# A change to a kernel

A Trainium2 kernel in raw Bass. Each change is traced through the code before it is run; then its result is given, and at the end why.

## The inputs

From the reference program:

~~~python
D_MODEL = 1024
BATCH = 1
SEQ = 256
DEPTH = 2
DEC_BATCH = 8
DEC_SEQ = 4
PAST_LEN = 2048
PAGE_SIZE = 128
RET_HEADS = 8
RET_DK = 64
RET_DV = 128
GLA_HEADS = 4
GLA_DK = 128
GLA_DV = 256
GLA_GATE_RANK = 16
GLA_GATE_NORM = 16.0
RWKV_HEADS = 16
RWKV_HD = 64
RWKV_W = RWKV_HEADS * RWKV_HD
RWKV_DECAY_RANK = 64
RWKV_A_RANK = 64
RWKV_GATE_RANK = 128
RWKV_GN_EPS = 64e-5
D_FF = 2816
N_EXPERTS = 8
TOP_K = 2
N_BRANCH = 3
CHUNK = 64
ROPE_BASE = 10000.0
EPS = 1e-6
RET_PROJ = 2 * RET_HEADS * RET_DK + 2 * RET_HEADS * RET_DV
GLA_PROJ = 2 * GLA_HEADS * GLA_DK + 2 * GLA_HEADS * GLA_DV + GLA_GATE_RANK
RWKV_PROJ = 3 * RWKV_W + RWKV_DECAY_RANK + RWKV_A_RANK + RWKV_GATE_RANK
MERGE_COLS = N_BRANCH * D_MODEL
IN_COLS = RET_PROJ + GLA_PROJ + RWKV_PROJ + MERGE_COLS
kernel_name = 'hybrid_retention_rwkv7_gla_decoder_step'
~~~

The reference program's inputs, by name, type and shape:

~~~text
x_prompt: float32 [1, 256, 1024]
x_sample: float32 [8, 4, 1024]
state_ret: float32 [2, 8, 8, 64, 128]
state_gla: float32 [2, 8, 4, 128, 256]
state_rwkv: float32 [2, 8, 16, 64, 64]
state_shift: float32 [2, 8, 3328]
norm_mix: float32 [2, 1024]
norm_ffn: float32 [2, 1024]
w_in: float32 [2, 1024, 12560]
gla_gk_up: float32 [2, 16, 512]
gla_gk_bias: float32 [2, 512]
gla_norm_w: float32 [2, 256]
rwkv_mu: float32 [2, 3328]
rwkv_w0: float32 [2, 1024]
rwkv_w_up: float32 [2, 64, 1024]
rwkv_a0: float32 [2, 1024]
rwkv_a_up: float32 [2, 64, 1024]
rwkv_g_up: float32 [2, 128, 1024]
rwkv_kk_scale: float32 [2, 1024]
rwkv_ka: float32 [2, 1024]
rwkv_rk: float32 [2, 16, 64]
rwkv_ln_w: float32 [2, 1024]
rwkv_ln_b: float32 [2, 1024]
w_branch: float32 [2, 3, 1024, 1024]
w_out: float32 [2, 1024, 1024]
ffn_w1: float32 [1, 1024, 2816]
ffn_w3: float32 [1, 1024, 2816]
ffn_w2: float32 [1, 2816, 1024]
moe_router: float32 [1, 1024, 8]
moe_w1: float32 [1, 8, 1024, 2816]
moe_w3: float32 [1, 8, 1024, 2816]
moe_w2: float32 [1, 8, 2816, 1024]
norm_final: float32 [1024]
~~~

## The kernel

This version passes the check below. Parts that the changes do not touch are left out, as marked.

~~~python
from contextlib import ExitStack, contextmanager
import numpy as np
import concourse.bass as bass
from concourse import mybir
F32 = mybir.dt.float32
U32 = mybir.dt.uint32
U8 = mybir.dt.uint8
ALU = mybir.AluOpType
ACT = mybir.ActivationFunctionType
D = 1024
DEPTH = 2
NP = 256
NB, NT = 8, 4
NS = NB * NT
T = NP + NS
TILE = 128
PAST = 2048
KT = D // 128
# ... lines 19 to 26 left out
NE = 8
CAP = 88
FIXED = NE - 1
# ... lines 30 to 130 left out
class Signals:
    def __init__(self, nc, phase):
        self.nc, self.phase, self.sems = nc, phase, {}
    def __call__(self, name):
        if name not in self.sems:
            self.sems[name] = self.nc.alloc_semaphore(name=f"{self.phase}_{name}")
# ... lines 137 to 140 left out
        sig = Signals(nc, name)
        with nc.Block() as block:
            yield block, sig
def rep(ap, axis, n):
    shape = list(ap.shape)
    return ap.unsqueeze(axis).to_broadcast(shape[:axis] + [n] + shape[axis:])
def wide(ap, n):
    return ap.to_broadcast(list(ap.shape[:-1]) + [n])
def build(nc, xT_in, w_mix, w_lora, w_rank, w_gkup, vec_in, vecf_in, router_in, w_ff, s_ret, s_gla, s_rw,
# ... lines 150 to 152 left out
    xT = sb("xT", [128, KT, T])
# ... lines 154 to 169 left out
    psum = nc.alloc_psum_tensor("psum", [128, 8 * 512], F32)
    bank = [psum[:, 512 * i:512 * i + 512] for i in range(8)]
    def cst(name):
        o, n = TABLE_AT[name]
        return table[:, o:o + n]
    ident, ones, headones, eye64 = cst("ident"), cst("ones"), cst("headones"), cst("eye64")
# ... lines 176 to 191 left out
    def grant(eng, *sems, by=1):
        for sem in sems:
            eng.sem_inc(sem, by)
# ... lines 195 to 249 left out
        before = STREAM[p - 1][1] if p else 0
# ... lines 251 to 299 left out
    def retention(nc, block, sig, layer, projected):
# ... lines 301 to 335 left out
        def _(pe):
            pe.wait_ge(projected("bank_free"), 3 * RING)
            with pe.Fori(0, PAIRS) as i:
# ... lines 339 to 356 left out
                nc.tensor.transpose(B[4][0:NS, 256:384], kr[:, SAMPLE], ident).then_inc(sig("kT"), 1)
# ... lines 358 to 453 left out
        def _(dve):
            grant(dve, sig("y"))
            with dve.Fori(0, PAIRS) as i:
# ... lines 457 to 460 left out
                nc.vector.tensor_tensor(c2[:, 1, :], B[1][:, 0:T], cst("ksin"), ALU.mult).then_inc(sig("cs"), 1)
# ... lines 462 to 480 left out
                nc.vector.tensor_tensor(kseq[0:NS], rep(ktokS[0:NS].rearrange("p h d -> p (h d)"), 1, NB),
                                        wide(cst("inseq")[0:NS].unsqueeze(2), 128), ALU.mult).then_inc(sig("kseq"), 1)
# ... lines 483 to 499 left out
    def gated_linear(nc, block, sig, layer, retained):
# ... lines 501 to 557 left out
        def _(pe):
# ... lines 559 to 577 left out
            def square_sum(i):
                pe.wait_ge(sig("o"), 2 * i + 2)
                pe.wait_ge(sig("stS"), NB * i + NB)
                for h in range(2):
                    last = mm(B[2][:, 0:T], ones, osq[:, h, :], start=(h == 0), stop=(h == 1))
                last.then_inc(sig("ss"), 1)
            def values_to_tokens(i):
                if i:
                    pe.wait_ge(sig("ln"), i)
                for t in range(2):
                    for h in range(2):
                        transpose(B[2][:, 256 * t + 128 * h:][:, 0:128], v(i, h)[:, 128 * t:128 * t + 128], ident)
                for h in range(2):
                    for r in range(4):
                        last = mm(B[3][NS * r:NS * r + NS, 128 * h:128 * h + 128], v(i, h)[:, SAMPLE], ident,
                                  start=True, stop=True)
                last.then_inc(sig("vT"), 1)
            def keys_to_tokens(i):
                pe.wait_ge(sig("kend"), i + 1)
                for t in range(3):
                    last = transpose(B[4][:, 128 * t:128 * t + 128], kend[:, 128 * t:128 * t + 128], ident)
# ... lines 599 to 604 left out
            def output(i, h):
# ... lines 606 to 612 left out
                mm(ob[:, SAMPLE], vtokS[0:NS, f], attS[0:NS, :], start=True, stop=False)
# ... lines 614 to 620 left out
            def sample_states(i):
                pe.wait_ge(sig("kseq"), i + 1)
                pe.wait_ge(sig("fin"), i + 1)
                for n in range(2):
                    for r in range(4):
                        rows = slice(NS * r, NS * r + NS)
# ... lines 627 to 630 left out
            for i in range(GLA_H):
                for L in range(NL):
                    scores(i, L)
                    rw(4)
                    if L == 1 and i:
                        square_sum(i - 1)
# ... lines 637 to 648 left out
            square_sum(GLA_H - 1)
        @block.scalar
        def _(act):
# ... lines 652 to 692 left out
            grant(act, sig("row"), by=2)
# ... lines 694 to 721 left out
        def _(dve):
# ... lines 723 to 738 left out
            def scale_keys(i):
# ... lines 740 to 743 left out
                tt(copies(kend[:, NP:]), rep(k(i)[:, SAMPLE], 1, 4), rep(fend[:, SAMPLE], 1, 4),
# ... lines 745 to 751 left out
            def take(i, L):
# ... lines 753 to 755 left out
                if L == 0:
# ... lines 757 to 760 left out
                    tt(attS[0:NS], ps[0:NS, 256:288], ident[0:NS, 0:NS], ALU.mult)
                    tt(att, both, rep(ident, 1, 2), ALU.mult).then_inc(sig("att"), 1)
                else:
                    dve.wait_ge(sig("att"), NL * i + L)
                    mask = level_mask(LEVELS[L - 1])
                    if LEVELS[L - 1] <= 2:
                        pred(attS[0:NS], mask[0:NS, 0:NS], ps[0:NS, 256:288])
                    pred(att, rep(mask, 1, 2), both).then_inc(sig("att"), 1)
# ... lines 769 to 775 left out
            def sequence_keys(i):
                dve.wait_ge(sig("ktok"), i + 1)
                tt(kseq, rep(ktokS, 1, 2), wide(cst("inseq4").unsqueeze(2), 128), ALU.mult).then_inc(sig("kseq"), 1)
# ... lines 779 to 801 left out
            grant(dve, sig("mixed"), sig("step"), by=2)
# ... lines 803 to 836 left out
    def rwkv(nc, block, sig, layer):
# ... lines 838 to 863 left out
        P1, P2, W, XX, P3, E = bank[0:6]
        LORA_W, LORA_A, LORA_G = P1, P2, P3
        SIDE_BANK = bank[6], bank[7]
# ... lines 867 to 870 left out
        TILES = (0, 0), (1, 1), (0, 1), (1, 0)
        nlev = len(LEVELS64) - 1
        keep64 = cst("keep64")
# ... lines 874 to 914 left out
        def _(pe):
# ... lines 916 to 940 left out
            def scores(i):
# ... lines 942 to 947 left out
                for n, src in enumerate((bt, kt)):
                    for cp in range(2):
                        for h, r in TILES:
# ... lines 951 to 954 left out
            def scores_rest(i):
# ... lines 956 to 960 left out
                for cp in range(2):
                    for h, r in TILES:
# ... lines 963 to 965 left out
                for h, g in TILES:
                    mm(half(BY_HEAD2[h], g)[:, 2 * CH:2 * CH + GT], half(at_rt, h)[:, 0, window(g)],
                       half(bt, h)[:, group(g)], start=True, stop=True)
                for h, g in TILES:
                    mm(half(BY_HEAD2[h], g)[:, 3 * CH:3 * CH + 2 * GT].rearrange("p (m s) -> p m s", m=2),
                       half(bt, h)[:, window(g)], half(at_rt, h)[:, :, group(g)], start=True, stop=True)
                for h, g in TILES:
                    mm(half(BY_HEAD2[h], g)[:, 3 * CH + 2 * GT:3 * CH + 3 * GT], half(kt, h)[:, window(g)],
                       half(at_rt, h)[:, 0, group(g)], start=True, stop=True)
                for h, g in TILES:
                    last = mm(half(BY_HEAD2[h], g)[:, 3 * CH + 3 * GT:4 * CH], half(kt, h)[:, window(g, NS)],
                              half(at_rt, h)[:, 1, group(g)], start=True, stop=True)
                last.then_inc(sig("X_init_ps"), 1)
            def to_tokens(out, name, *sources):
                for n, src in enumerate(sources):
                    last = nc.tensor.transpose(out[:, 128 * n:128 * n + 128], src, ident)
# ... lines 982 to 1025 left out
            def right_side(i):
# ... lines 1027 to 1041 left out
                for b in range(NB // 2):
                    for h, g in TILES:
# ... lines 1044 to 1046 left out
            def key_value(i):
# ... lines 1048 to 1051 left out
                for cp in range(2):
                    for r, h in TILES:
# ... lines 1054 to 1066 left out
            def carry(i):
# ... lines 1068 to 1073 left out
                for cp in range(2):
                    for r, h in TILES:
# ... lines 1076 to 1078 left out
            def output_early(i):
                for cp in range(2):
                    for r, h in TILES:
                        mm(unit(half(OUT[r], h), 2 * cp + r), half(vtok, r)[:, 2 * cp + h], half(PkPr, r)[:, 2 * cp + h, 1],
                           start=(cp == 0), stop=False)
                for cp in range(2):
                    for r, h in TILES:
# ... lines 1086 to 1088 left out
                for g, h in TILES:
# ... lines 1090 to 1095 left out
            def sample_state(i):
                pe.wait_ge(sig("Q"), i + 1)
                pe.wait_ge(sig("seq"), i + 1)
                for b in range(NB // 2):
                    for g, h in TILES:
# ... lines 1101 to 1184 left out
        def _(act):
            cp = ACT.Copy
            def ac(out, in_, func, **kw):
                return nc.scalar.activation(out, in_, func, **kw)
# ... lines 1189 to 1197 left out
            def gates(i):
# ... lines 1199 to 1204 left out
                nc.scalar.preload_act_table_set("natural_log_exp_and_others")
# ... lines 1206 to 1284 left out
        def _(dve):
            tt, stt, ts = nc.vector.tensor_tensor, nc.vector.scalar_tensor_tensor, nc.vector.tensor_scalar
            pred, copy = nc.vector.copy_predicated, nc.vector.tensor_copy
            def then(ins, name, n):
                ins.then_inc(sig(name), 1)
                dve.wait_ge(sig(name), n)
# ... lines 1291 to 1326 left out
            def to_chunk_end(i):
                dve.wait_ge(sig("eend"), i + 1)
                for n, (src, dst) in enumerate(((bt, bh), (kt, kh))):
                    tt(chunks(dst), chunks(src), wide(eend[:, 0:4].unsqueeze(2), CH), ALU.mult)
                    last = tt(bk[:, :, NS * n:NS * n + GT].rearrange("p g (b t) -> p g b t", t=NT),
# ... lines 1332 to 1334 left out
            def decayed_states(i):
# ... lines 1336 to 1341 left out
                tt(dgm, rep(eye64, 1, 3), wide(edec[i % 2][:, 1:4].unsqueeze(2), CH), ALU.mult).then_inc(sig("dgm"), 1)
# ... lines 1343 to 1347 left out
            def clear_inverse(i):
                copy(X, rep(eye64, 1, 6))
                copy(XT, rep(eye64, 1, 6)).then_inc(sig("eye"), 1)
            def start_inverse(i):
                dve.wait_ge(sig("X_init_ps"), i + 1)
                dve.wait_ge(sig("eye"), i + 1)
                pred(by_head(X), rep(first_mask, 2, 2), SCORES2[:, :, 0:3 * CH].rearrange("p h (c s) -> p c h s", c=3))
                copy(AT[:, 4:6, 0:GT], SCORES2[:, :, 3 * CH:3 * CH + GT]).then_inc(sig("X"), 1)
                pred(Po, rep(sample_mask[3], 1, 2), SCORES2[:, :, 3 * CH + GT:3 * CH + 2 * GT]).then_inc(sig("Po"), 1)
                pred(XT[:, 4:6, 0:GT], rep(sample_mask[0], 1, 2), SCORES2[:, :, 3 * CH:3 * CH + GT])
                pred(Pk[:, :, 0:GT], rep(sample_mask[2], 1, 2), SCORES2[:, :, 3 * CH + 2 * GT:3 * CH + 3 * GT])
                dve.wait_ge(sig("Po"), i + 1)
                pred(Po, rep(sample_mask[4], 1, 2), SCORES2[:, :, 3 * CH + 3 * GT:4 * CH]).then_inc(sig("Ps"), 1)
                dve.wait_ge(sig("AT"), i + 1)
                pred(by_head(XT[:, 0:4]), rep(rep(mask64(1), 1, 2), 1, 2), score_units(0, 0)).then_inc(sig("XT"), 1)
            def mask_scores(i):
                tt(by_head(bPb[:, :, 1]), score_units(0, 1), rep(rep(cst("causal64"), 1, 2), 1, 2), ALU.mult)
                tt(PkPr.rearrange("p (c h) m s -> p c h (m s)", h=2),
                   SCORES[:, :, 2 * 128:4 * 128].rearrange("p h (c x) -> p c h x", c=2),
                   rep(rep(cst("strict_causal64"), 1, 2), 1, 2), ALU.mult).then_inc(sig("Pk"), 1)
            def level(i, n):
                dve.wait_ge(sig("X_ps"), i * nlev + n + 1)
                if n == 0:
                    pred(XT[:, 4:6, 0:GT], rep(sample_mask[1], 1, 2), u(W[:, 6 * CH:8 * CH], 2)[:, :, 0:GT])
                if n < nlev - 1:
                    pred(X[:, 0:4], rep(mask64(LEVELS64[n + 1], True), 1, 4), u(XX[:, 0:NP], 4))
                pred(XT[:, 0:4], rep(mask64(LEVELS64[n + 1]), 1, 4), u(XX[:, NP:2 * NP], 4)).then_inc(sig("X"), 1)
            def sequence_keys(i):
                dve.wait_ge(sig("ktok"), i + 1)
                tt(bkseq.rearrange("p b h s -> p b (h s)"), rep(ktok[:, 4:6].rearrange("p h s -> p (h s)"), 1, NB // 2),
                   wide(cst("ingroup").unsqueeze(2), 2 * CH), ALU.mult).then_inc(sig("seq"), 1)
# ... lines 1379 to 1431 left out
            copy(Po, rep(eye64[:, GT:2 * GT], 1, 2)).then_inc(sig("padded"), 1)
            dve.wait_ge(sig("padded"), 1)
            then(copy(Pk[:, :, NS:NS + GT], rep(eye64[:, 0:GT], 1, 2)), "padded", 2)
# ... lines 1435 to 1490 left out
    def mix_out(nc, block, sig, layer, delta):
# ... lines 1492 to 1495 left out
        SUM, OUT, DOWN, LG = bank[7], bank[4:7], bank[4:6], bank[0]
# ... lines 1497 to 1515 left out
        def _(pe):
            def logits(k):
# ... lines 1518 to 1520 left out
                last = nc.tensor.matmul(LG[0:NE, 0:T], router[:, k, :], xT[:, k, :], start=(k == 0), stop=(k == KT - 1))
                if k == KT - 1:
                    last.then_inc(sig("logits"), 1)
            for n in range(2 * RING):
# ... lines 1525 to 1529 left out
                for k in range(KT):
                    if n == 1:
                        pe.wait_ge(delta("y"), k + 1)
                    mm = nc.tensor.matmul(bank[n % 4][:, 0:T], ring[:, n % RING, k, :], x[k], start=(k == 0),
# ... lines 1534 to 1548 left out
            nc.tensor.matmul(SUM[:, 0:T], ones, sqacc, start=True, stop=False)
            if not dense:
                logits(5)
            pe.wait_ge(sig("square"), KT)
            nc.tensor.matmul(SUM[:, 0:T], ones, sq[:, 1, :], start=False, stop=True).then_inc(sig("sum"), 1)
# ... lines 1554 to 1556 left out
            if dense:
                for n in range(UP_SLABS):
# ... lines 1559 to 1562 left out
                    for k in range(KT):
                        if n == 0:
                            pe.wait_ge(sig("normed"), k + 1)
                        mm = nc.tensor.matmul(bank[n % 4][:, 0:T], ring[:, n % RING, k, :], hT[:, k, :],
                                              start=(k == 0), stop=(k == KT - 1))
                    mm.then_inc(slab_done, 1)
                for m in range(KT):
                    if m >= 2:
                        pe.wait_ge(sig("mixed"), KT + m - 1)
                    for c in range(3):
# ... lines 1573 to 1576 left out
                        slab_products(pe, j % RING, DOWN[m % 2][:, 0:T], hid, n=6 if c == 2 else KT, k0=KT * c, last=FT)
        @block.scalar
        def _(act):
            ac = nc.scalar.activation
            def square(n):
                act.wait_ge(sig("mixed"), n + 1)
                if n % KT >= 2:
                    act.wait_ge(sig("summed"), n - 1 - n // KT)
                ac(sq[:, n % 2, :], xT[:, n % KT, :], ACT.Square).then_inc(sig("square"), 1)
            for m in range(KT):
# ... lines 1587 to 1589 left out
                ac(gate[:, m % 2, :], bank[2 * m % 4][:, 0:T], ACT.Sigmoid).then_inc(sig("gate"), 1)
            nc.scalar.preload_act_table_set("natural_log_exp_and_others")
            for k in range(KT):
                square(k)
            act.wait_ge(sig("sum"), 1)
            ac(lnv, SUM[:, 0:T], ACT.Ln, scale=1.0 / D, bias=eps).then_inc(sig("lnv"), 1)
            act.wait_ge(sig("lnv"), 1)
            ac(rs, lnv, ACT.Exp, scale=-0.5).then_inc(sig("rs"), 1)
            if dense:
                for f in range(FT):
# ... lines 1600 to 1602 left out
                    ac(act1[:, f % 2, :], bank[2 * f % 4][:, 0:T], ACT.Silu).then_inc(sig("silu"), 1)
                for k in range(KT):
                    square(KT + k)
        @block.vector
        def _(dve):
            tt, stt = nc.vector.tensor_tensor, nc.vector.scalar_tensor_tensor
            def add_slab(n, src):
                tt(xT[:, n % KT, :], xT[:, n % KT, :], src, ALU.add).then_inc(sig("mixed"), 1)
            def add_square(n):
                dve.wait_ge(sig("square"), n + 1)
# ... lines 1613 to 1617 left out
            if not dense:
                tt(router[:, :, :], router[:, :, :], wide(vec[:, V_FFN:V_FFN + KT].unsqueeze(2), NE),
                   ALU.mult).then_inc(sig("router"), 1)
            for m in range(KT):
# ... lines 1622 to 1624 left out
                tt(part[:, m % 2, :], bank[n % 4][:, 0:T], gate[:, m % 2, :], ALU.mult).then_inc(sig("part"), 1)
# ... lines 1626 to 1632 left out
            if dense:
                dve.wait_ge(sig("rs"), 1)
                for k in range(KT):
                    stt(out=hT[:, k, :], in0=xT[:, k, :], scalar=vec[:, V_FFN + k:V_FFN + k + 1], in1=rs, op0=ALU.mult,
                        op1=ALU.mult).then_inc(sig("normed"), 1)
                for f in range(FT):
# ... lines 1639 to 1641 left out
                    tt(hid[:, f, :], bank[n % 4][:, 0:T], act1[:, f % 2, :], ALU.mult).then_inc(sig("product"), 1)
                for m in range(KT):
                    dve.wait_ge(slab_done, FF0 + UP_SLABS + 3 * m + 3)
                    add_slab(KT + m, DOWN[m % 2][:, 0:T])
# ... lines 1646 to 1648 left out
        return rs
    def experts(nc, block, sig, layer, merge, rs):
        w = Work()
        w.at = 8 * T
        htok, htok2 = w(2, D), w(2, 128)
# ... lines 1654 to 1660 stand in the diff
        before, ctlf = w(MAXP, NE), w(MAXP + 1)
        pick = w(2, 3, CAP)
        gather, gated = w(3, CAP), w(3, CAP)
        scatter = w(T)
        hg, hid = w(KT, CAP), w(FT, CAP)
        act1, oT, otok = w(2, CAP), w(2, CAP), w(2, 128)
        lnv = w(T)
        sq = hid.rearrange("p f c -> p (f c)")[:, 0:4 * T].rearrange("p (n t) -> p n t", n=4)
        down_ring = proj[:, :, :].rearrange("p n t -> p (n t)")[:, 0:6 * D].rearrange("p (s k n) -> p s k n", s=6, k=KT)
# ... lines 1670 to 1676 stand in the diff
        def passes(eng):
            eng.wait_ge(sig("ctl"), 1)
            return eng.value_load(ctl[0:1, MAXP:MAXP + 1], min_val=1, max_val=MAXP)
        def count(p, per, k):
            i, done = p
            return i * per + (done * per + k)
# ... lines 1683 to 1685 left out
        def _(sp):
            def freed_up(p, n):
                if n >= RING:
                    return count(p, FF_SLABS, FF0 + n - RING + 1)
                return count(p, FF_SLABS, FF0 - FF_SLABS + max(range(n, UP_SLABS, RING)) + 1)
            def load_up(p, e, n):
                load_ff_slab(sp, e, n, n % RING, freed_up(p, n))
            def load_down(p, e, d):
                if d >= DRING:
                    sp.wait_ge(slab_done, count(p, FF_SLABS, FF0 + UP_SLABS + d - DRING + 1))
                else:
                    sp.wait_ge(slab_done, count(p, FF_SLABS, FF0 - DRING + d + 1))
# ... lines 1698 to 1710 left out
            with sp.Fori(0, rest) as i:
                e = sp.value_load(ctl[0:1, bass.ds(i, 1)], min_val=0, max_val=NE)
                following = sp.value_load(ctl[0:1, bass.ds(i + 1, 1)], min_val=0, max_val=NE)
# ... lines 1714 to 1734 left out
        def _(pe):
            mm = nc.tensor.matmul
            def logits_to_tokens():
                pe.wait_ge(sig("lgn"), 1)
                for i in range(2):
                    nc.tensor.transpose(LT[:, NE * i:NE * i + NE], lgn[0:NE, 128 * i:128 * i + 128], ident[0:NE, 0:NE])
                for r in range(4):
                    mm(LT[NS * r:NS * r + NS, 2 * NE:3 * NE], lgn[0:NE, SAMPLE], ident[0:NE, 0:NE], start=True, stop=True)
                for i in range(2):
                    mm(LT[:, NE * (3 + i):NE * (4 + i)], rs[0:1, 128 * i:128 * i + 128], ones[0:1, 0:NE], start=True,
                       stop=True)
                for r in range(4):
                    last = mm(LT[NS * r:NS * r + NS, 5 * NE:6 * NE], rs[0:1, SAMPLE], ones[0:1, 0:NE], start=True,
                              stop=True)
                last.then_inc(sig("lt"), 1)
            def tokens(i):
                for k in range(KT):
                    last = nc.tensor.transpose(bank[2 + 2 * i + k // 4][:, 128 * (k % 4):128 * (k % 4) + 128],
                                               xT[:, k, 128 * i:128 * i + 128], ident)
                last.then_inc(sig("htok_ps"), 1)
            def sample_tokens():
                for k in range(KT):
                    r = k % 4
                    last = mm(bank[6][NS * r:NS * r + NS, 128 * (k // 4):128 * (k // 4) + 128], xT[:, k, SAMPLE], ident,
                              start=True, stop=True)
# ... lines 1760 to 1778 stand in the diff
            def gather_tokens(n):
                pe.wait_ge(sig("picked"), n)
                for j in range(2):
                    for r in range(4):
                        rows = slice(NS * r, NS * r + NS)
                        mm(HG[r][:, CAP * j:CAP * j + CAP], htok2[rows, j, :], gather[rows, 2, :], start=(j == 0), stop=False)
                for r in range(4):
                    for j in range(2):
                        k = 4 * j + r
                        for i in range(2):
                            for c in range(2):
                                last = mm(HG[r][64 * c:64 * c + 64, CAP * j:CAP * j + CAP],
# ... lines 1791 to 1793 left out
            def up(p, n, turn):
# ... lines 1795 to 1799 left out
                pe.wait_ge(sig("w3_free" if n % 2 else "w1_free"), turn * (RING // 2) + count(p, FT, n // 2 + 1))
                if n in (2, 3):
                    pe.wait_ge(sig("oT"), count(p, KT, n - 1))
                narrow_products(pe, s, bank[n % 4][:, 0:CAP], hg)
            def scatter_matrix(p):
                pe.wait_ge(sig("gated"), count(p, 1, 1))
                pe.wait_ge(sig("w3_free"), count(p, FT, FT + 1))
                for i, (a, n) in enumerate(TILES):
                    last = nc.tensor.transpose(SC[0:CAP, a:a + n], gated[0:n, i, :], ident[0:n, 0:n])
                last.then_inc(sig("scatter_ps"), 1)
            def down(p, t, m):
                i, done = p
                pe.wait_ge(sig("oT"), t * 2 + count(p, KT, m + 1))
                for c in range(3):
# ... lines 1814 to 1816 left out
                    for k in range(n):
                        for h in range(2):
                            last = mm(DOWN[m][64 * h:64 * h + 64, 0:CAP], down_ring[:, d, k, 64 * h:64 * h + 64],
                                      hid[:, KT * c + k, :], start=(KT * c + k == 0), stop=(KT * c + k == FT - 1))
                    last.then_inc(slab_done, 1)
            def add_up(p, t, m):
                if m == 0:
# ... lines 1824 to 1833 stand in the diff
                with pe.Fori(0, UP_SLABS // RING) as g:
                    for n in range(RING):
                        up(p, n, g)
# ... lines 1837 to 1851 stand in the diff
                last = mm(SUM[:, 0:T], ones, sq[:, k % 4, :], start=(k == 0), stop=(k == KT - 1))
                last.then_inc(sig("summed"), 1)
            logits_to_tokens()
            for i in range(2):
# ... lines 1856 to 1862 stand in the diff
            keep_busy(1, bank[3])
            with pe.Fori(0, FIXED) as i:
                expert((i, 0))
            rest = passes(pe)
# ... lines 1867 to 1883 stand in the diff
            ac, cp = nc.scalar.activation, ACT.Copy
            def silu(p, f):
                act.wait_ge(slab_done, count(p, FF_SLABS, FF0 + 2 * f + 1))
                if f == 0:
                    settle(act)
                act.wait_ge(sig("w3_free"), count(p, FT, f + 1))
                ac(act1[:, f % 2, :], bank[2 * f % 4][:, 0:CAP], ACT.Silu).then_inc(sig("w1_free"), 1)
            def take_down(p, m):
                act.wait_ge(slab_done, count(p, FF_SLABS, FF0 + UP_SLABS + 3 * m + 3))
                ac(oT[:, m % 2, :], DOWN[m % 2][:, 0:CAP], cp).then_inc(sig("oT"), 1)
            def take_scatter(p):
                act.wait_ge(sig("scatter_ps"), count(p, 1, 2))
                act.wait_ge(sig("sc_ps"), count(p, KT, 2))
# ... lines 1897 to 1918 stand in the diff
                    ac(htok[:, i, 512 * b:512 * b + 512], bank[2 + 2 * i + b], cp)
# ... lines 1920 to 1926 stand in the diff
                expert((i, 0))
            rest = passes(act)
# ... lines 1929 to 1943 stand in the diff
            act.wait_ge(sig("lnv"), 1)
            ac(lgn, lnv, ACT.Exp, scale=-0.5).then_inc(sig("rs"), 1)
        @block.vector
        def _(dve):
            tt, ts, stt = nc.vector.tensor_tensor, nc.vector.tensor_scalar, nc.vector.scalar_tensor_tensor
            copy, reduce = nc.vector.tensor_copy, nc.vector.tensor_reduce
            steps = [0]
            def then(ins):
                steps[0] += 1
                ins.then_inc(sig("route"), 1)
                dve.wait_ge(sig("route"), steps[0])
            def flat(x):
                return x.rearrange("p c i -> p (c i)")
# ... lines 1957 to 1962 stand in the diff
            dve.wait_ge(sig("lt"), 1)
            then(copy(lg, LT[:, 0:3 * NE].rearrange("p (i e) -> p i e", i=3)))
            for i in range(3):
                last = nc.vector.max(best[:, i, :], lg[:, i, :])
# ... lines 1967 to 1969 left out
            tt(ex, best[:, :, 1], best[:, :, 0], ALU.subtract).then_inc(sig("dif"), 1)
            dve.wait_ge(sig("dif"), 1)
            then(copy(idx, pick8))
            choice = idx[:, :, 0:2].rearrange("p i c -> p c i")
# ... lines 1974 to 1980 stand in the diff
            then(ts(over, RANK[:, 0:3 * NE].rearrange("p (i e) -> p i e", i=3), float(CAP), 1e6, ALU.is_ge, ALU.mult))
            then(tt(place_of, over, RANK[:, 0:3 * NE].rearrange("p (i e) -> p i e", i=3), ALU.add))
            for c in range(2):
                last = tt(placed[:, c], hot[:, c], place_of, ALU.mult)
            then(last)
            then(reduce(flat(slot), placed.rearrange("p c i e -> p (c i) e"), mybir.AxisListType.X, ALU.add))
            then(tt(slot, slot, base, ALU.add))
            copy(total, RANK[:, 3 * NE:4 * NE])
# ... lines 1989 to 1996 stand in the diff
                    dve.wait_ge(sig("hg_ps"), done + (r + 1))
                    last = tt(hg[:, r::4, :], HG[r][:, 0:2 * CAP].rearrange("p (j n) -> p j n", j=2),
                              column_of(vec[:, V_FFN + r:V_FFN + KT:4], CAP), ALU.mult)
                last.then_inc(sig("hg"), 1)
# ... lines 2001 to 2005 left out
            then(ts(npass, total, float(CAP), None, ALU.is_gt))
            for c in range(2, -(-T // CAP)):
                then(ts(more, total, float(CAP * c), None, ALU.is_gt))
                then(tt(npass, npass, more, ALU.add))
            then(nc.vector.tensor_tensor_scan(end, cst("ones")[:, 0:NE], npass, 0.0, ALU.mult, ALU.add))
            then(tt(first, end, npass, ALU.subtract))
            then(stt(out=first, in0=first, scalar=float(NE - 1), in1=cst("iota8"), op0=ALU.add, op1=ALU.subtract))
            then(ts(first, first, float(CAP), -1e6, ALU.mult, ALU.add))
            then(ts(over, over, 1e-6, 0.5, ALU.mult, ALU.is_gt))
            then(tt(over, over, rep(first, 1, 3), ALU.mult))
            for c in range(2):
                last = tt(more_of[:, c], hot[:, c], over, ALU.mult)
# ... lines 2018 to 2020 left out
            then(tt(before, rep(end, 1, MAXP), wide(cst("passno").unsqueeze(2), NE), ALU.is_le))
            then(reduce(ctlf[:, 0:MAXP], before, mybir.AxisListType.X, ALU.add))
            then(ts(ctlf[:, 0:MAXP], ctlf[:, 0:MAXP], 1.0, float(NE), ALU.add, ALU.min))
            then(ts(ctlf[:, MAXP:], end[:, NE - 1:], 1.0, None, ALU.add))
            copy(ctl[:, :], ctlf).then_inc(sig("ctl"), 1)
            def choose(p, f):
                if f == 2:
                    equal().then_inc(sig("pick"), 1)
                elif f == 3:
                    dve.wait_ge(sig("pick"), count(p, 5, 1))
                    tt(pick.rearrange("p c i n -> p (c i) n"), pick.rearrange("p c i n -> p (c i) n"),
                       column_of(flat(gate2), CAP), ALU.mult).then_inc(sig("pick"), 1)
                elif f == 4:
                    dve.wait_ge(sig("pick"), count(p, 5, 2))
                    dve.wait_ge(sig("scatter_ps"), count(p, 1, 1))
                    tt(gated, pick[:, 0], pick[:, 1], ALU.add).then_inc(sig("gated"), 1)
                elif f == 5:
                    ts(slot, slot, float(-CAP), None, ALU.add).then_inc(sig("pick"), 1)
                elif f == 6:
                    dve.wait_ge(sig("pick"), count(p, 5, 3))
                    equal().then_inc(sig("pick"), 1)
                elif f == 7:
                    dve.wait_ge(sig("pick"), count(p, 5, 4))
                    dve.wait_ge(sig("hg_ps"), count(p, 4, 4))
                    tt(gather, pick[:, 0], pick[:, 1], ALU.add).then_inc(sig("pick"), 1)
                elif f == 8:
                    dve.wait_ge(sig("pick"), count(p, 5, 5))
                    tt(gather, gather, column_of(weight, CAP), ALU.mult).then_inc(sig("picked"), 1)
# ... lines 2049 to 2055 stand in the diff
                    if f == 0:
                        settle(dve)
                    dve.wait_ge(sig("w1_free"), count(p, FT, f + 3))
                    tt(hid[:, f, :], bank[(2 * f + 1) % 4][:, 0:CAP], act1[:, f % 2, :],
                       ALU.mult).then_inc(sig("w3_free"), 1)
                    choose(p, f)
# ... lines 2062 to 2069 stand in the diff
            with dve.Fori(0, rest) as i:
                expert((i, FIXED))
            LAST = rest * KT + FIXED * KT
# ... lines 2073 to 2079 stand in the diff
                    op1=ALU.mult).then_inc(sig("normed"), 1)
    def project_in(nc, block, sig, layer):
        kept = Kept()
        w = Work()
        w.at = kept.end
# ... lines 2085 to 2089 left out
        SUM, GK, LORA = bank[7], bank[4], bank[5:7]
        Z = bank[4:8]
        first = layer == 0
        @block.sync
        def _(sp):
            if first:
                sp.dma_start(table[:, 0:FRONT], table_in[:, 0:FRONT]).then_inc(sig("front"), 16)
                for k in range(0, KT, 2):
                    sp.dma_start(xT[:, k:k + 2, :], xT_in[:, k:k + 2, :]).then_inc(sig(f"x{k}"), 16)
# ... lines 2099 to 2114 left out
        def _(pe):
# ... lines 2116 to 2119 left out
            mm(SUM[:, 0:T], ones, sqacc, start=True, stop=True).then_inc(sig("sum"), 1)
# ... lines 2121 to 2131 left out
            for n in range(3 * RING):
# ... lines 2133 to 2135 left out
                slab_products(pe, n % RING, bank[n % 4][:, 0:T], hT)
# ... lines 2137 to 2145 left out
        def _(act):
            ac, cp = nc.scalar.activation, ACT.Copy
            def evacuate(n, func=cp):
                act.wait_ge(slab_done, slabs_before(layer, S_RET) + n + 1)
                ac(proj[:, n, :], bank[n % 4][:, 0:T], func).then_inc(sig("bank_free"), 1)
            nc.scalar.preload_act_table_set("natural_log_exp_and_others")
            if first:
                for k in range(KT):
# ... lines 2154 to 2156 left out
                    ac(sq[:, k % 2, :], xT[:, k, :], ACT.Square).then_inc(sig("square"), 1)
            act.wait_ge(sig("sum"), 1)
            ac(lnv, SUM[:, 0:T], ACT.Ln, scale=1.0 / D, bias=eps).then_inc(sig("lnv"), 1)
# ... lines 2160 to 2188 left out
            nc.scalar.preload_act_table_set("natural_log_exp_and_others")
        @block.vector
        def _(dve):
# ... lines 2192 to 2196 left out
            if first:
                for k in range(KT):
                    dve.wait_ge(sig("square"), k + 1)
# ... lines 2200 to 2210 left out
            for k in range(KT):
                stt(out=hT[:, k, :], in0=xT[:, k, :], scalar=vec[:, V_MIX + k:V_MIX + k + 1], in1=rs, op0=ALU.mult,
# ... lines 2213 to 2226 left out
            for h in range(GLA_H):
                nc.vector.tensor_tensor_scan(kept.cum[:, h, :], cst("keep"), la[:, h, :], 0.0, ALU.mult, ALU.add)
# ... lines 2229 to 2243 left out
def kernel(**inputs):
# ... lines 2245 to 2292 left out
    toks = np.concatenate([a["x_prompt"][0], a["x_sample"].reshape(NS, D)])
    arrays = {
        "xT": toks.T.reshape(KT, 128, T).transpose(1, 0, 2),
        "w_mix": w_mix, "w_lora": w_lora, "w_rank": w_rank, "w_gkup": a["gla_gk_up"], "vec": vec,
        "vecf": feat(a["norm_final"]), "router": a["moe_router"][0].reshape(KT, 128, NE).transpose(1, 0, 2),
# ... lines 2298 to 2328 left out
~~~

## The check

Each version is built for the chip and then run in the instruction-level simulator with its race detector on. The run must end, and the outputs must be finite and agree with the reference within bounds. A version can fail by a data race, a semaphore race, a deadlock, NaN or inf, wrong values, a read of memory that it has not written, or a refusal by the build. The simulator fills memory that was never written with NaN and refuses most reads of bytes that still belong to an earlier tile. The race detector takes semaphore waits and drains, with what follows from them, as order. Queue order serves between TensorE's matmuls and transposes, except in the row-tile case below; on another engine it does not order a compute instruction's write after an earlier compute instruction's read, whatever the distance. It also counts as data races, when nothing orders them, two engines on one PSUM bank and 32-partition quadrant, reads included; two matmuls from different row tiles of one tiling mode into one bank and quadrant; and two Pool instructions in which different Q7 cores both read or both write the same 16 partitions, the cores being counted from each operand's start partition. A wait on an engine's compute instruction covers its earlier compute instructions. Most reads of SBUF or PSUM bytes last written under another tensor's name are refused, padding included.

## Change 1, to the kernel above

~~~diff
--- before.py
+++ after.py
@@ -1654,7 +1654,7 @@
         slot, base, gate2, weight = w(2, 3), w(2, 3), w(2, 3), w(3)
         lgn = w(T)
         lg, best, pick8 = w(3, NE), w(3, NE), w(3, NE).bitcast(U32)
-        idx, hot, member, place_of, over = w(3, NE), w(2, 3, NE), w(3, NE), w(3, NE), w(3, NE)
+        idx, hot, member, place_of, over = w(3, NE), w(2, 3, NE), w(5, NE), w(3, NE), w(3, NE)
         placed, more_of, extra = w(2, 3, NE), w(2, 3, NE), w(2, 3)
         ex, den = w(3), w(3)
         total, npass, more, end, first = w(NE), w(NE), w(NE), w(NE), w(NE)
@@ -1670,7 +1670,8 @@
         DRING = 6
         down_in = [sig(f"down_in{s}") for s in range(DRING)]
         LG, LT, RANK = bank[0], bank[1], bank[0][:, 0:4 * NE]
-        HG, SC, DOWN, OTOK, ADD, SUM = bank[4:8], bank[1], bank[2:4], bank[6], bank[7], bank[0]
+        HG, SC, DOWN, SUM = bank[4:8], bank[1], bank[2:4], bank[0]
+        OTOK, ADD = (bank[6], bank[4]), (bank[7], bank[5])
         FF0 = slabs_before(layer, len(STREAM))
         FREED = 4, 5, 6, 7, 0, 1, 2, 3
         TILES = ((0, 128), (128, 128), (256, 32))
@@ -1760,19 +1761,13 @@
                 last.then_inc(sig("htok_ps"), 1)
             def ranks():
                 pe.wait_ge(sig("member"), 1)
-                for i in range(3):
-                    o = RANK[:, NE * i:NE * i + NE]
-                    for j in range(i):
-                        mm(o, ones, member[:, j, :], start=(j == 0), stop=False)
-                    if i < 2:
-                        mm(o, cst("strict"), member[:, i, :], start=(i == 0), stop=True)
+                mm(RANK, cst("strict"), member[:, 0:4, :], start=True, stop=False)
+                mm(RANK[:, NE:4 * NE], ones, rep(member[:, 0, :], 1, 3), start=False, stop=False)
+                mm(RANK[:, 2 * NE:4 * NE], ones, rep(member[:, 1, :], 1, 2), start=False, stop=False)
                 for r in range(4):
-                    mm(RANK[NS * r:NS * r + NS, 2 * NE:3 * NE], cst("strict")[0:NS, 0:NS], member[0:NS, 2, :], start=False,
-                       stop=True)
-                for j in range(3):
-                    n = TILES[j][1]
-                    last = mm(RANK[:, 3 * NE:4 * NE], ones[0:n], member[0:n, j, :], start=(j == 0), stop=(j == 2))
-                last.then_inc(sig("rank"), 1)
+                    mm(RANK[NS * r:NS * r + NS, 2 * NE:3 * NE], cst("strict")[0:NS, 0:NS], member[0:NS, 4, :], start=False,
+                       stop=False)
+                mm(RANK[:, 3 * NE:4 * NE], ones[0:NS], member[0:NS, 4, :], start=False, stop=True).then_inc(sig("rank"), 1)
             def keep_busy(n, unused):
                 for k in range(n):
                     mm(unused[:, 0:T], ones, xT[:, k, :], start=True, stop=True)
@@ -1824,10 +1819,10 @@
                     pe.wait_ge(sig("hg"), count(p, 1, 2))
                 pe.wait_ge(sig("otok"), t * 2 + count(p, KT, m + 1))
                 pe.wait_ge(sig("added"), t * 2 + count(p, KT, m + 1))
-                mm(ADD[:, 0:T], otok[0:CAP, m % 2, :], scatter[0:CAP, :], start=True, stop=True).then_inc(sig("sc_ps"), 1)
+                mm(ADD[m][:, 0:T], otok[0:CAP, m, :], scatter[0:CAP, :], start=True, stop=True).then_inc(sig("sc_ps"), 1)
             def to_tokens(p, t, m):
-                pe.wait_ge(sig("oT"), t * 2 + count(p, KT, m + 2))
-                nc.tensor.transpose(OTOK[0:CAP, 0:128], oT[:, (m + 1) % 2, :], ident).then_inc(sig("otok_ps"), 1)
+                pe.wait_ge(sig("oT"), t * 2 + count(p, KT, m + 3))
+                nc.tensor.transpose(OTOK[m][0:CAP, 0:128], oT[:, m, :], ident).then_inc(sig("otok_ps"), 1)
             def expert(p):
                 pe.wait_ge(sig("hg"), count(p, 1, 1))
                 settle(pe)
@@ -1837,15 +1832,17 @@
                 for n in range(UP_SLABS // RING * RING, UP_SLABS):
                     up(p, n, 0)
                 scatter_matrix(p)
-                pe.wait_ge(sig("otok"), count(p, KT, 1))
-                pe.wait_ge(sig("added"), count(p, KT, 1))
+                pe.wait_ge(sig("otok"), count(p, KT, 2))
+                pe.wait_ge(sig("added"), count(p, KT, 2))
                 gather_tokens(count(p, 1, 2))
                 pe.wait_ge(sig("w3_free"), count(p, FT, FT + 2))
                 settle(pe)
                 with pe.Fori(0, KT // 2) as t:
                     for m in range(2):
                         down(p, t, m)
+                    for m in range(2):
                         add_up(p, t, m)
+                    for m in range(2):
                         to_tokens(p, t, m)
             def square_sum(k):
                 pe.wait_ge(sig("square"), k + 1)
@@ -1856,7 +1853,7 @@
                 tokens(i)
             ranks()
             sample_tokens()
-            keep_busy(5, bank[7])
+            keep_busy(3, bank[7])
             pe.wait_ge(sig("htok"), 1)
             gather_tokens(1)
             pe.wait_ge(sig("zeroed"), 1)
@@ -1867,17 +1864,11 @@
             with pe.Fori(0, rest) as i:
                 expert((i, FIXED))
             LAST = rest * KT + FIXED * KT
-            pe.wait_ge(sig("otok"), LAST + 1)
-            pe.wait_ge(sig("added"), LAST + 1)
-            mm(ADD[:, 0:T], otok[0:CAP, 0, :], scatter[0:CAP, :], start=True, stop=True).then_inc(sig("sc_ps"), 1)
-            pe.wait_ge(sig("oT"), LAST + 2)
-            nc.tensor.transpose(OTOK[0:CAP, 0:128], oT[:, 1, :], ident).then_inc(sig("otok_ps"), 1)
-            for k in range(3):
-                square_sum(k)
-            pe.wait_ge(sig("otok"), LAST + 2)
-            pe.wait_ge(sig("added"), LAST + 2)
-            mm(ADD[:, 0:T], otok[0:CAP, 1, :], scatter[0:CAP, :], start=True, stop=True).then_inc(sig("sc_ps"), 1)
-            for k in range(3, KT):
+            for m in range(2):
+                pe.wait_ge(sig("otok"), LAST + (m + 1))
+                pe.wait_ge(sig("added"), LAST + (m + 1))
+                mm(ADD[m][:, 0:T], otok[0:CAP, m, :], scatter[0:CAP, :], start=True, stop=True).then_inc(sig("sc_ps"), 1)
+            for k in range(KT):
                 square_sum(k)
         @block.scalar
         def _(act):
@@ -1897,22 +1888,24 @@
                 ac(scatter[0:CAP, :], SC[0:CAP, 0:T], cp)
             def take_tokens(p, m):
                 act.wait_ge(sig("otok_ps"), count(p, KT, m + 1))
-                ac(otok[0:CAP, (m + 1) % 2, :], OTOK[0:CAP, 0:128], cp).then_inc(sig("otok"), 1)
+                ac(otok[0:CAP, m % 2, :], OTOK[m % 2][0:CAP, 0:128], cp).then_inc(sig("otok"), 1)
             def expert(p):
+                nc.scalar.preload_act_table_set("silu_and_others")
                 for f in range(FT):
                     silu(p, f)
                 nc.scalar.preload_act_table_set("natural_log_exp_and_others")
-                for m in range(KT):
+                for m in range(0, KT, 2):
                     take_down(p, m)
-                    if m == 1:
+                    take_down(p, m + 1)
+                    if m == 0:
                         take_scatter(p)
                     take_tokens(p, m)
+                    take_tokens(p, m + 1)
             def square(k):
                 if k >= 4:
                     act.wait_ge(sig("summed"), k - 3)
                 ac(sq[:, k % 4, :], xT[:, k, :], ACT.Square).then_inc(sig("square"), 1)
-            grant(act, sig("w1_free"), sig("oT"), by=2)
-            grant(act, sig("otok"))
+            grant(act, sig("w1_free"), sig("oT"), sig("otok"), by=2)
             for i in range(2):
                 act.wait_ge(sig("htok_ps"), i + 1)
                 for b in range(2):
@@ -1920,7 +1913,6 @@
                 if i == 0:
                     act.wait_ge(sig("dif"), 1)
                     ac(ex, ex, ACT.Exp).then_inc(sig("exp"), 1)
-            nc.scalar.preload_act_table_set("silu_and_others")
             act.wait_ge(sig("htok_ps"), 3)
             ac(htok2, bank[6][:, 0:256].rearrange("p (j n) -> p j n", j=2), cp).then_inc(sig("htok"), 1)
             with act.Fori(0, FIXED) as i:
@@ -1929,15 +1921,11 @@
             with act.Fori(0, rest) as i:
                 expert((i, FIXED))
             LAST = rest * KT + FIXED * KT
-            act.wait_ge(sig("added"), LAST + 1)
+            act.wait_ge(sig("added"), LAST + 2)
             settle(act)
-            for k in range(2):
-                square(k)
-            act.wait_ge(sig("otok_ps"), LAST + 1)
-            ac(otok[0:CAP, 1, :], OTOK[0:CAP, 0:128], cp).then_inc(sig("otok"), 1)
-            for k in range(2, KT):
+            for k in range(KT):
                 if k >= KT - 2:
-                    act.wait_ge(sig("added"), LAST + (k - KT + 4))
+                    act.wait_ge(sig("added"), LAST + (k - KT + 5))
                 square(k)
             act.wait_ge(sig("summed"), KT)
             ac(lnv, SUM[:, 0:T], ACT.Ln, scale=1.0 / D, bias=eps).then_inc(sig("lnv"), 1)
@@ -1957,6 +1945,7 @@
             def equal():
                 return tt(pick.rearrange("p c i n -> p (c i) n"), rep(cst("column"), 1, 6), column_of(flat(slot), CAP),
                           ALU.is_equal)
+            then(nc.vector.memset(member, 0.0))
             dve.wait_ge(merge("logits"), 1)
             dve.wait_ge(merge("rs"), 1)
             tt(lgn[0:NE], LG[0:NE, 0:T], rs[0:NE], ALU.mult).then_inc(sig("lgn"), 1)
@@ -1974,7 +1963,8 @@
             for c in range(2):
                 last = tt(hot[:, c], rep(cst("iota8"), 1, 3), column_of(idx[:, :, c], NE), ALU.is_equal)
             then(last)
-            tt(member, hot[:, 0], hot[:, 1], ALU.add).then_inc(sig("member"), 1)
+            tt(member[:, 0:2], hot[:, 0, 0:2], hot[:, 1, 0:2], ALU.add)
+            tt(member[:, 4], hot[:, 0, 2], hot[:, 1, 2], ALU.add).then_inc(sig("member"), 1)
             ts(base, choice, float(CAP), None, ALU.mult)
             copy(weight, LT[:, 3 * NE:6 * NE:NE])
             dve.wait_ge(sig("rank"), 1)
@@ -1989,8 +1979,9 @@
             then(equal())
             then(tt(gather, pick[:, 0], pick[:, 1], ALU.add))
             tt(gather, gather, column_of(weight, CAP), ALU.mult).then_inc(sig("picked"), 1)
-            nc.vector.memset(oT[:, 1, :], 0.0)
-            nc.vector.memset(otok[:, 0, :], 0.0)
+            grant(dve, sig("w3_free"), sig("added"), by=2)
+            grant(dve, sig("scatter_ps"))
+            nc.vector.memset(otok, 0.0)
             nc.vector.memset(scatter, 0.0).then_inc(sig("zeroed"), 1)
             def take_gathered(done):
                 for r in range(4):
@@ -2049,7 +2040,7 @@
             def add_up(p, m):
                 dve.wait_ge(sig("sc_ps"), count(p, KT, m + 1))
                 k = (m - 2) % KT
-                tt(xT[:, k, :], xT[:, k, :], ADD[:, 0:T], ALU.add).then_inc(sig("added"), 1)
+                tt(xT[:, k, :], xT[:, k, :], ADD[m % 2][:, 0:T], ALU.add).then_inc(sig("added"), 1)
             def expert(p):
                 for f in range(FT):
                     dve.wait_ge(slab_done, count(p, FF_SLABS, FF0 + 2 * f + 2))
@@ -2062,8 +2053,6 @@
                 take_gathered(count(p, 4, 4))
                 for m in range(KT):
                     add_up(p, m)
-            grant(dve, sig("w3_free"), by=2)
-            grant(dve, sig("added"), sig("scatter_ps"))
             with dve.Fori(0, FIXED) as i:
                 expert((i, 0))
             rest = passes(dve)
@@ -2073,7 +2062,7 @@
             for m in range(2):
                 dve.wait_ge(sig("sc_ps"), LAST + (m + 1))
                 settle(dve)
-                tt(xT[:, KT - 2 + m, :], xT[:, KT - 2 + m, :], ADD[:, 0:T], ALU.add).then_inc(sig("added"), 1)
+                tt(xT[:, KT - 2 + m, :], xT[:, KT - 2 + m, :], ADD[m][:, 0:T], ALU.add).then_inc(sig("added"), 1)
             dve.wait_ge(sig("rs"), 1)
             for k in range(KT):
                 stt(out=hT[:, k, :], in0=xT[:, k, :], scalar=vecf[:, k:k + 1], in1=lgn, op0=ALU.mult,
~~~

### Trace

1. Hunks in order.
- `member` grows from `w(3, NE)` to `w(5, NE)`; later Work views move 16 words.
- `OTOK` becomes banks 6 and 4, `ADD` banks 7 and 5.
- `ranks()` becomes three wide matmuls, four 32-row ones and a total, in bank 0.
- `add_up` and `to_tokens` index by `m`; `to_tokens` waits `oT` at `m + 3`.
- The PE `expert` waits `otok` and `added` at `count(p, KT, 2)` and runs its t loop as down, down, add, add, transpose, transpose.
- `keep_busy(3, ...)`; the PE tail is two adds, then eight square sums.
- ACT: `take_tokens` by parity, pairs of `take_down`, `take_scatter` at m == 0, the silu preload inside `expert`, grants of 2, a new tail.
- DVE: a memset of `member`, two sums into it, earlier grants, a memset of both `otok` slots, `ADD[m % 2]`, tail `ADD[m]`.

2. Ranks, values. RANK has 32 columns: tile 0 at 0..7, tile 1 at 8..15, samples at 16..23, totals at 24..31. `mm(RANK, cst("strict"), member[:, 0:4, :], start=True` gives strict·m0, strict·m1, 0, 0, because slots 2 and 3 keep the memset. `ones` times m0 three times adds to 8..31; `ones` times m1 twice adds to 16..31. The sample matmuls add strict·m4 to 16..23 in each quadrant, and the last adds the 32-row sum to 24..31. The old formula gave m0+m1+strict·m2 for samples and m0+m1+m2 for totals, so the values match.

3. Ranks, written-bits. The first matmul covers all 32 columns and 128 partitions with start, so every later add finds its bit set. Does the missing `stop=True` on columns 0..23 matter? The Trainium skill's PSUM page says `last_mm` acts as flag 0 and that a synchronised read inside a group is allowed. DVE reads after `rank`, on the last PE instruction. The 32-row matmuls all use row tile 0, so no two row tiles of one mode meet in bank 0.

4. Ranks, operands. The moving operands are `[128,4,8]`, `[128,3,8]` and `[128,2,8]`, and the outputs are flat 32, 24 and 16 columns. Counts match; a zero step on a read is a valid pattern. Elsewhere an output is split by `rearrange("p (m s) -> p m s", m=2)` for a 3-D moving operand, which may be only style. Whether the builder compares shapes or counts is not printed; no line shows a refusal. This stays a residual risk.

5. `member` initialisation. `then(nc.vector.memset(member, 0.0))` waits for completion on `route`, so the two later sums are ordered after it. All five slots are written before PE reads. `member` is signalled by the second sum, and that wait covers the first. The memset now precedes `dve.wait_ge(merge("logits"), 1)`: could mix_out still use those bytes? By the printed allocations `member` starts near word 2304+2048+256+21+288+72+24+48 = 5061. DVE has by then consumed the mixing slabs; still in flight can be the norm and logits chain: `sq`, `sqacc`, `lnv`, `rs`, `router`, `xT`. The addresses of `sq`, `lnv` and `rs` are left out (1492 to 1495), as is the phase boundary (137 to 140). No printed line places them there; the question stays open, with little weight.

6. `oT` and DOWN. The grant is 2 and `take_down` number g raises `oT` to g+3. `down` g waits g+1, so take g-2 has emptied `DOWN[m]`. Trip t=0 of expert 0 waits 1 and 2, met by the grant; t=1 waits 3 and 4, takes 0 and 1; t=3 waits 7 and 8. `to_tokens` g waits g+3, exactly take g, and reads `oT[:, m, :]`, which that take wrote. No first read of an unset `oT` remains, so dropping its memset is sound. Overwriting: take g+2 waits on `slab_done` of down g+2, issued after transpose g on PE. The next expert's `up` n=2 waits 8i+1 and n=3 waits 8i+2, which are the last takes from banks 2 and 3.

7. `otok` and OTOK. Take g raises `otok` to g+3. `add_up` g waits g+1, so take g-2 is finished; it reads `otok[m]`, the data of column block g-2, matching DVE's `k = (m - 2) % KT`. The transpose into `OTOK[m]` follows that wait on PE, so ACT's earlier read of the bank is over. ACT's rewrite of `otok[m]` waits `otok_ps` g+1, which follows add g on PE. For g = 0 and 1 the data is the memset of `otok` and `scatter`, covered by `zeroed`.

8. `added` and ADD. DVE add g raises `added` to g+3; PE add g waits g+1, so add g-2 has left that bank. DVE waits `sc_ps` g+1 and reads `ADD[m % 2]`, the same parity.

9. HG sharing. HG is banks 4 to 7, now all shared. Before the next gather PE waits `otok` and `added` at 8i+2, the takes and adds through 8i-1: banks 6, 4, 7 and 5 are empty. After it, `add_up` m=0 waits `hg` at `count(p, 1, 2)`, hence all four HG reads, before writing bank 7; banks 5, 6 and 4 follow on PE. The first gather follows `htok`, signalled after ACT's copies from banks 4, 5 and 6.

10. `scatter`. ACT's `take_scatter` waits `sc_ps` 8i+2, so both adds for the former expert have read the old matrix. Add 2 waits `otok` 8i+3, a take issued after `take_scatter`, and so sees the new one. Bank 1 is reused in the next expert after PE has waited `oT` for takes later than `take_scatter`.

11. Does the loop close on itself? ACT does take 0, take 1, scatter, tokens 0, tokens 1. PE does down 0, down 1, add 0, add 1, transpose 0, transpose 1. The scatter needs add 1, which needs `otok` and `added` 8i+2, held from before, and `hg` 2, which DVE gives before its adds. Nothing waits on a later item. Trip t=1 needs takes 0 and 1 and DVE adds 0 and 1, all issued earlier. No cycle.

12. Grants moved earlier. `w3_free`, `added` and `scatter_ps` rise before the memsets. The first expert still waits `hg` on PE, after DVE's RANK and LT reads, so banks 0 and 1 are free; PE waits `zeroed` before any add. ACT's first silu needs `slab_done` from that expert. Totals are 2, 2 and 1, as every count assumes.

13. Tail. After LAST adds, `added` is LAST+2. PE waits `otok` and `added` LAST+1 and LAST+2, met, and writes banks 7 and 5. DVE adds to xT blocks 6 and 7, reaching LAST+3 and LAST+4. ACT waits LAST+2, then LAST+3 for k=6 (6-8+5) and LAST+4 for k=7. `sq` lies over `hid`: LAST+2 implies the last loop add, which follows the last two `down` calls on PE, so `hid` is no longer read. Square sums use bank 0; ACT's reads there are its own earlier silus and DVE reads none of it late.

14. Table preload. `silu_and_others` is loaded at every expert's start and the logarithm set after its silus, and Exp for `ex` runs before the first. The activation functions keep matching sets.

15. Weighing. The new counts close at the first, middle and last trips. The riskiest new access is PE's write of banks 4 and 5 between gathers; `pe.wait_ge(sig("added"), count(p, KT, 2))`, its `otok` twin and the `hg` wait close it. What remains is the early memset against an unseen layout, then the flat output of the wide rank matmuls. The forecast is a pass.

Verdict before the run: it passes the check (chance of passing: 77 in 100).

### Result

The version passed the check.

## Why change 1 passed

A near version deadlocked:

~~~text
DeadlockException: Deadlock detected!
simulate(): machine quiescent with 7 timeline(s) still parked — deadlock:
  The program has branches, so an instruction said to be still to come may never run.
  Core 0: PE is stuck at I-19274 (RegisterAlu, just before kernel.py:1870): moe_otok (Sem229) is 66 and must be >= 67. Everything found on this core that adds to it has run; ACT I-19800 (Activation, kernel.py:1891) is the last in program order.
  Core 0: ACT is stuck at I-19814 (Activation, kernel.py:1907): moe_summed (Sem234) is 0 and must be >= 1. PE I-19285 (Matmult, kernel.py:1849) would add 1, but comes 5 instructions after I-19274, where PE is stuck; 7 more instructions would add to it.
[cut]
~~~

From that version to this one:

~~~diff
--- before.py
+++ after.py
@@ -1866,5 +1866,5 @@
             LAST = rest * KT + FIXED * KT
             for m in range(2):
-                pe.wait_ge(sig("otok"), LAST + (m + 3))
+                pe.wait_ge(sig("otok"), LAST + (m + 1))
                 pe.wait_ge(sig("added"), LAST + (m + 1))
                 mm(ADD[m][:, 0:T], otok[0:CAP, m, :], scatter[0:CAP, :], start=True, stop=True).then_inc(sig("sc_ps"), 1)
~~~

The near version broke in the PE tail. `grant(act, sig("w1_free"), sig("oT"), sig("otok"), by=2)` starts `otok` at 2, and each `take_tokens` adds 1. All LAST takes now run inside the expert loops, and the tail take on ACT is removed, so `otok` ends at LAST + 2.

The tail add for `m` reads `otok[m]`, written by take LAST - 2 + m. That take brings the count to LAST + 1 + m, which is what `pe.wait_ge(sig("otok"), LAST + (m + 1))` asks: LAST + 1, then LAST + 2.

The near version waits for LAST + (m + 3). Its message gives 66 against 67, so at `m` = 0 LAST is 64: 66 is 2 + 64, and the message finds no increment left to run. PE stops before the tail adds and square sums. ACT then waits for `summed` to reach 1, which the square sum queued behind the stuck PE instruction would supply.

The rule comes from the code and the message: a wait cannot exceed the grant plus every increment that has run or can still run.

The trace in hindsight. Steps 7 and 13 decide it: take g raises `otok` to g+3, so the last reaches LAST+2, and the tail waits "LAST+1 and LAST+2, met". Step 15 ranks the sharing of banks 4 and 5 above this tail wait, where the near version failed.

Step 4 left the builder's acceptance of the flat rank outputs open, and step 5 the early memset against left-out allocations. The pass settles the first for this build and the second for the simulated run and its race detector. Step 5's claim that DVE has consumed the mixing slabs rested on left-out lines. Chip behaviour: not run.

To carry over. When a software-pipelined loop takes over work that its tail used to do, check each tail wait against the initial grant plus all increments that the new program still runs. Where the wait guards a read, check that it names the increment that produced the slot being read, a later compute increment of the same engine, or an increment that follows from a wait on the producer or a drain after it, and that this increment still runs and comes before the slot is overwritten.
